# A change to a kernel

A Trainium2 kernel in Tile for eight cores. Each change is traced through the code before it is run; then its result is given, and at the end why.

## The inputs

From the reference program:

~~~python
D_MODEL = 1024
BATCH = 1
SEQ = 1024
DEPTH = 1
DEC_BATCH = 1
DEC_SEQ = 1024
PAST_LEN = 128
HEAD_DIM = 64
N_HEADS_A = D_MODEL // (2 * HEAD_DIM)
N_HEADS_B = D_MODEL // (2 * HEAD_DIM)
N_KV_B = N_HEADS_B // 4
WIDTH_A = N_HEADS_A * HEAD_DIM
WIDTH_B = N_HEADS_B * HEAD_DIM
MIX_WIDTH = WIDTH_A + WIDTH_B
KV_WIDTH_B = N_KV_B * HEAD_DIM
IN_COLS = 3 * WIDTH_A + WIDTH_B + 2 * KV_WIDTH_B
IN_SPLITS = (WIDTH_A, 2 * WIDTH_A, 3 * WIDTH_A, 3 * WIDTH_A + WIDTH_B, 3 * WIDTH_A + WIDTH_B + KV_WIDTH_B)
DILATED_PATTERNS = ((128, 1), (512, 4), (2048, 16))
N_MEM = 256
N_HEADS_MEM = 4
HEAD_DIM_MEM = D_MODEL // N_HEADS_MEM
D_FF = 2816
CONV_W = 3
GRID_W = 64
ROPE_THETA = 10000.0
Q_BLOCK = 128
LN_EPS = 1e-5
RMS_EPS = 1e-6
kernel_name = 'hybrid_dilated_axial_gqa_encoder'
_first_inputs = setup_float32
_narrow_inputs = setup_float32
~~~

The reference program's inputs, by name, type and shape, before any split over the cores:

~~~text
x_prompt: bfloat16 [1, 1024, 1024]
x_sample: bfloat16 [1, 1024, 1024]
mem_prompt: bfloat16 [1, 256, 1024]
mem_sample: bfloat16 [1, 256, 1024]
w_in: bfloat16 [1, 1024, 2304]
q_norm_g: bfloat16 [1, 64]
k_norm_g: bfloat16 [1, 64]
out_norm_a: bfloat16 [1, 512]
out_norm_b: bfloat16 [1, 512]
w_o: bfloat16 [1, 1024, 1024]
ln1_g: bfloat16 [1, 1024]
ln1_b: bfloat16 [1, 1024]
wc_q: bfloat16 [1, 1024, 1024]
wc_k: bfloat16 [1, 1024, 1024]
wc_v: bfloat16 [1, 1024, 1024]
wc_o: bfloat16 [1, 1024, 1024]
ln2_g: bfloat16 [1, 1024]
ln2_b: bfloat16 [1, 1024]
w_up: bfloat16 [1, 1024, 5632]
conv_w: bfloat16 [1, 3, 2816]
conv_b: bfloat16 [1, 2816]
w_down: bfloat16 [1, 2816, 1024]
ln3_g: bfloat16 [1, 1024]
ln3_b: bfloat16 [1, 1024]
~~~

## The kernel

This version passes the check below. Parts that the changes do not touch are left out, as marked.

~~~python
import math
import ml_dtypes
import numpy as np
import concourse.bass as bass
from concourse import mybir
F32 = mybir.dt.float32
BF = mybir.dt.bfloat16
F16 = mybir.dt.float16
ACT = mybir.ActivationFunctionType
ALU = mybir.AluOpType
AX = mybir.AxisListType
GROUP = [list(range(8))]
CORES = ("core_a", "core_b", "hbm")
NEG = -1.0e30
ALPHA = 2.0 ** 0.25
NFF = 22
def input_shard_spec():
    row = (None, CORES, None)
    col = (None, None, CORES)
    return {"wc_k": col, "wc_v": col, "x_prompt": row, "x_sample": row, "mem_prompt": row, "mem_sample": row}
def _rope(pos, dim):
    inv = 10000.0 ** (-np.arange(0, dim, 2, dtype=np.float64) / dim)
    ang = pos[:, None] * inv[None, :]
    return np.cos(ang), np.sin(ang)
def _tables():
    bf = ml_dtypes.bfloat16
# ... lines 27 to 30 left out
    cr, sr = _rope(t // 64, 32)
    cc, sc = _rope(t % 64, 32)
    cb = np.concatenate([cr, cr, cc, cc], 1)
    sb = np.concatenate([sr, -sr, sc, -sc], 1)
    def lay(m):
        return np.ascontiguousarray(m.reshape(8, 128, 64).transpose(1, 0, 2))
    tac, tas = lay(ca).astype(bf), lay(sa).astype(bf)
    tbc, tbs = lay(cb).astype(np.float32), lay(sb).astype(np.float32)
    p = np.arange(128)[:, None]
    x = np.arange(256)[None, :]
    def band(d):
        return np.where(np.abs(d) <= 64, 0.0, NEG)
    ms = np.stack([band(x - p), band(x - 64 - p), band(x - 128 - p)], 1)
    mt = band(64 + p - x)
# ... lines 45 to 47 left out
    for h in range(2):
        jq = 128 * h + p
        cnt = (np.abs(jq - x) <= 64).astype(np.float64) + ((jq - x) % 4 == 0)
        m23.append(np.where(cnt > 0, np.log(np.maximum(cnt, 1)), NEG))
    m23 = np.stack(m23, 1)
    sel = np.zeros((128, 4, 4, 128))
# ... lines 54 to 57 left out
    masks = np.concatenate([ms, mt4, m23], 1).astype(bf)
    return dict(tac=tac, tas=tas, tbc=tbc, tbs=tbs, masks=masks,
                sel=sel.astype(bf), idb=np.eye(128).astype(bf), idh=np.eye(128).astype(np.float16))
def inst(i):
    return getattr(i, "ins", i)
class K:
    def __init__(self, tc, ins, outs):
        self.tc, self.nc, self.ins, self.outs = tc, tc.nc, ins, outs
        self.flip = 0
    def load(self, out, in_):
        return self.nc.sync.dma_start(out=out, in_=in_)
    def evac(self, out, in_, eng=None):
        if eng is None:
            self.flip += 1
            eng = "v" if self.flip % 2 else "s"
        if eng == "v":
            self.nc.vector.tensor_copy(out, in_)
        else:
            self.nc.scalar.copy(out, in_)
    def s2(self):
        return self.ps.tile([128, 1024], F32, name="s2", tag="S2", bufs=2)
    def p1(self, shape, dtype=F32):
        return self.ps.tile(shape, dtype, name="p1", tag="P1", bufs=1)
    def a1(self, shape, dtype=F32):
        return self.ps.tile(shape, dtype, name="a1", tag="A1", bufs=3)
    def consts(self):
        nc, ins = self.nc, self.ins
        tb = _tables()
        cp = self.cp
        self.idb = cp.tile([128, 128], BF, name="idb")
        self.idh = cp.tile([128, 128], F16, name="idh")
        self.load(self.idb[:], nc.inline_tensor(tb["idb"], "c_idb")[:, :])
        self.tb = tb
    def att_consts(self):
        nc, tb, ap = self.nc, self.tb, self.ap
        ins = self.ins
        self.tac = ap.tile([128, 8, 64], BF, name="tac")
        self.tas = ap.tile([128, 8, 64], BF, name="tas")
        cb = ap.tile([128, 8, 64], F32, name="cb", tag="P12", bufs=2)
        sb = ap.tile([128, 8, 64], F32, name="sb", tag="P12", bufs=2)
        self.load(cb[:], nc.inline_tensor(tb["tbc"], "c_tbc")[:, :, :])
        self.load(sb[:], nc.inline_tensor(tb["tbs"], "c_tbs")[:, :, :])
        gb = ap.tile([128, 128], BF, name="gb")
        self.load(gb[:, 0:64], ins["q_norm_g"][0].partition_broadcast(128))
        self.load(gb[:, 64:128], ins["k_norm_g"][0].partition_broadcast(128))
        self.tbc = ap.tile([128, 8, 128], F32, name="tbc")
        self.tbs = ap.tile([128, 8, 128], F32, name="tbs")
        for t, base in ((self.tbc, cb), (self.tbs, sb)):
            for z in range(2):
                c = slice(64 * z, 64 * z + 64)
                nc.vector.scalar_tensor_tensor(t[:, :, c], base[:], (1.0, 8.0)[z], gb[:, c].unsqueeze(1).to_broadcast([128, 8, 64]),
                                               op0=ALU.mult, op1=ALU.mult)
        self.load(self.tac[:], nc.inline_tensor(tb["tac"], "c_tac")[:, :, :])
        self.load(self.tas[:], nc.inline_tensor(tb["tas"], "c_tas")[:, :, :])
        self.load(self.idh[:], nc.inline_tensor(tb["idh"], "c_idh")[:, :])
        self.masks = ap.tile([128, 7, 256], BF, name="masks")
        self.load(self.masks[:], nc.inline_tensor(tb["masks"], "c_masks")[:, :, :])
        self.sel = ap.tile([128, 4, 4, 128], BF, name="sel")
        self.load(self.sel[:], nc.inline_tensor(tb["sel"], "c_sel")[:, :, :, :])
        self.nhalf = self.cp.tile([128, 16], F32, name="nhalf")
        nc.vector.memset(self.nhalf[:], -0.5)
    def load_win(self):
        nc, ins = self.nc, self.ins
        pid = nc.sync.partition_id()
        w = ins["w_in"][0].rearrange("(k p) n -> p k n", p=128)
        self.win = self.ap.tile([128, 8, 384], BF, name="win")
        grp = pid // 4
        offs = [pid * 64, 512 + pid * 64, 1024 + pid * 64, 2176 + grp * 64, 1536 + pid * 64, 2048 + grp * 64]
        for j, o in enumerate(offs):
            self.load(self.win[:, :, 64 * j:64 * j + 64], w[:, :, bass.ds(o, 64)])
    def own_x(self):
        nc, ins, cp = self.nc, self.ins, self.cp
        self.xown = []
        for n in ("x_prompt", "x_sample"):
            xo = cp.tile([128, 1024], BF, name="xown", tag="xo", bufs=2)
            self.load(xo[:], ins[n][0])
            self.xown.append(xo)
    def own_mem(self):
        self.mo = []
        for n in ("mem_prompt", "mem_sample"):
            mo = self.wp.tile([32, 1024], BF, name="mo", tag="x1", bufs=2)
            self.load(mo[:], self.ins[n][0])
            self.mo.append(mo)
    def gather(self, dst, src):
        with self.tc.collective(replica_groups=GROUP, shared_outs=[dst], sems=1) as cc:
            (r,) = cc.sems
            inc = cc.remote_dma_broadcast_einops(dst, src, remote_sem=r, repeat="R p f -> S p R f")
            cc.wait_inc(r, inc, acquire=[dst])
    def transpose_x(self, b):
        nc = self.nc
        xT = self.cp.tile([128, 8, 1024], BF, name="xT", tag="kva" if b == 0 else "wco", bufs=1)
        ps = self.a1([128, 8, 128], BF)
        for k in range(8):
            nc.tensor.transpose(ps[:, k, :], self.xown[b][:, 128 * k:128 * k + 128], self.idb[:])
        own = self.wp.tile([128, 1024], BF, name="xTo", tag="tT", bufs=3)
        self.evac(own[:], ps[:].rearrange("p k t -> p (k t)"), "v")
        self.gather(xT[:], own[:])
        return xT
    def transpose_mem(self):
        nc = self.nc
        ps = self.a1([128, 8, 2, 32], BF)
        for b in range(2):
            for k in range(8):
                nc.tensor.transpose(ps[:, k, b, :], self.mo[b][:, 128 * k:128 * k + 128], self.idb[0:32, 0:32])
        own = self.wp.tile([128, 512], BF, name="mTo", tag="tT", bufs=3)
        self.evac(own[:], ps[:].rearrange("p k b t -> p (k b t)"), "v")
        self.memT = self.cp.tile([128, 8, 512], BF, name="memT", tag="wq", bufs=1)
        self.gather(self.memT[:], own[:])
    def proj_tiles(self, b):
        nc, ap = self.nc, self.ap
        pa = ap.tile([128, 8, 257], BF, name="pa", tag="pa", bufs=2)
        nc.gpsimd.memset(pa[:, :, 256:257], 1.0)
        qkA = ap.tile([128, 8, 128], BF, name="qkA", tag="qkA", bufs=2)
        qkB = ap.tile([128, 8, 128], F16, name="qkB", tag="qkB", bufs=2)
        self.pj.append((pa, qkA, qkB, {}))
    def proj_mm(self, b, i, n):
        nc = self.nc
        pa, _, _, qkfs = self.pj[b]
        h, o = i // 4, i % 4
        if o == 0:
            qkfs[h] = self.ap.tile([128, 4, 128], F32, name="qkf", tag="qkf", bufs=2)
        qkf = qkfs[h]
        p3 = self.s2()[:].rearrange("p (j n) -> p j n", j=2) if n == 2 else self.a1([128, 1, 384])[:]
        for j in range(n):
            for k in range(8):
                nc.tensor.matmul(p3[:, j, 0:384], lhsT=self.xT[b][:, i + j, 128 * k:128 * k + 128],
                                 rhs=self.win[:, k, :], start=(k == 0), stop=(k == 7))
        nc.scalar.copy(qkf[:, o:o + n, :], p3[:, :, 256:384])
        nc.scalar.copy(pa[:, i:i + n, 0:256], p3[:, :, 0:256])
    def rope(self, b, h):
        nc, ap = self.nc, self.ap
        pa, qkA, qkB, qkfs = self.pj[b]
        qkf = qkfs[h]
        i4 = slice(4 * h, 4 * h + 4)
        sq = ap.tile([128, 4, 128], F32, name="sq", tag="sq", bufs=1)
        nc.scalar.activation(sq[:], qkf[:], ACT.Square)
        u = ap.tile([128, 4, 128], F32, name="u", tag="u", bufs=1)
        w = ap.tile([128, 4, 128], F32, name="w", tag="w", bufs=1)
        nc.vector.tensor_tensor(u[:], qkf[:], self.tbc[:, i4, :], op=ALU.mult)
        ss = ap.tile([128, 8], F32, name="ss", tag="ss", bufs=2)
        nc.vector.tensor_reduce(ss[:], sq[:].rearrange("p i (n e) -> p (i n) e", n=2), axis=AX.X, op=ALU.add)
        rs = ap.tile([128, 8], F32, name="rs", tag="rs", bufs=2)
        nc.vector.tensor_scalar(ss[:], ss[:], 64.0e-6, None, op0=ALU.add)
        nc.gpsimd.tensor_tensor(rs[:], ss[:], self.nhalf[:, 0:8], op=ALU.pow)
        nc.vector.tensor_tensor(w[:], qkf[:], self.tbs[:, i4, :], op=ALU.mult)
        v = lambda t: t[:].rearrange("p i (m h e) -> p (i m) h e", m=4, h=2)
        nc.vector.tensor_tensor(v(u)[:, :, 0, :], v(u)[:, :, 0, :], v(w)[:, :, 1, :], op=ALU.add)
        nc.vector.tensor_tensor(v(u)[:, :, 1, :], v(u)[:, :, 1, :], v(w)[:, :, 0, :], op=ALU.add)
        nc.vector.tensor_tensor(qkB[:, i4, :].rearrange("p i (n e) -> p (i n) e", n=2),
                                u[:].rearrange("p i (n e) -> p (i n) e", n=2),
                                rs[:].unsqueeze(2).to_broadcast([128, 8, 64]), op=ALU.mult)
    def rope_a(self, b, h):
        nc, ap = self.nc, self.ap
        pa, qkA, _, _ = self.pj[b]
        i4 = slice(4 * h, 4 * h + 4)
        ua = ap.tile([128, 4, 128], BF, name="ua", tag="ua", bufs=1)
        wa = ap.tile([128, 4, 128], BF, name="wa", tag="wa", bufs=1)
# ... lines 215 to 220 left out
        nc.vector.tensor_tensor(o[:, :, 1, :], va(ua[:])[:, :, 1, :], va(wa[:])[:, :, 0, :], op=ALU.add)
    def qk_trans(self, b, h):
        nc = self.nc
        _, qkA, qkB, _ = self.pj[b]
# ... lines 225 to 234 left out
    def qk_tiles(self):
        nc, ap = self.nc, self.ap
        self.qk = []
        for b in range(2):
            st = []
            for dt, wrap in ((F16, 0), (BF, 64)):
                qT = ap.tile([128, 1024], dt, name="qT", tag="qT%d" % wrap, bufs=2)
                kT = ap.tile([128, 1024 + wrap], dt, name="kT", tag="kT%d" % wrap, bufs=2)
# ... lines 243 to 247 left out
    def neg_half(self, dst, neg, ident, h, strided=False):
        nc = self.nc
        ps = self.a1([65, 512])
        for a in range(4):
            if strided:
                o, n = ps[64:65, a:512:4], 2 * a + h
            else:
                o, n = ps[64:65, 128 * a:128 * a + 128], 4 * h + a
            nc.tensor.matmul(o, lhsT=neg[:, n:n + 1], rhs=ident[:], start=True, stop=True)
        nc.scalar.copy(dst[64:65, 512 * h:512 * h + 512], ps[64:65, :])
    def b_max(self, b, h, a):
        nc, ap = self.nc, self.ap
        qT, kT = self.qk[b][0:2]
        st = self.at[b]
        if a == 0:
            st["m"] = ap.tile([128, 4], F32, name="mB", tag="mB", bufs=2)
            if h == 0:
                st["neg"] = ap.tile([128, 8], F16, name="negB", tag="negB", bufs=2)
        m = st["m"]
        i = 4 * h + a
        ps = self.s2()
# ... lines 269 to 271 left out
        if a % 2 == 1:
            sc = ap.tile([128, 1024], BF, name="sc", tag="sc", bufs=2)
# ... lines 274 to 279 left out
    def b_neg(self, b, h):
        self.neg_half(self.qk[b][0], self.at[b]["neg"], self.idh, h)
    def b_exp(self, b, h, j):
        nc = self.nc
        qT, kT = self.qk[b][0:2]
        if h == 0 and j == 0:
            self.PB[b] = self.cp.tile([128, 8, 1024], BF, name="PB", tag=("wo", "wco")[b], bufs=1)
        ps = self.s2()
        for z in range(2):
            i = 2 * j + z
            nc.tensor.matmul(ps[:, 512 * z:512 * z + 512], lhsT=kT[:, 128 * i:128 * i + 128],
                             rhs=qT[:, 512 * h:512 * h + 512], start=True, stop=True)
        nc.scalar.activation(self.PB[b][:, 2 * j:2 * j + 2, 512 * h:512 * h + 512], ps[:].rearrange("p (z n) -> p z n", z=2), ACT.Exp)
    def b_pv(self, b, h):
# ... lines 294 to 301 left out
        rd = ap.tile([128, 4], F32, name="rdB", tag="rdB", bufs=2)
# ... lines 303 to 305 left out
    def a_max(self, b, g):
        nc, ap = self.nc, self.ap
        qT, kT = self.qk[b][2:4]
        st = self.at[b]
        if g == 0:
            st["mA"] = ap.tile([128, 16], F32, name="mA", tag="mA", bufs=2)
        m = st["mA"]
        junk = ap.tile([128, 256], BF, name="junk", tag="junk", bufs=2)
        ps = self.a1([128, 2, 256])
# ... lines 315 to 330 left out
        if g == 7:
            st["negA"] = neg = ap.tile([128, 16], BF, name="negA", tag="negA", bufs=2)
            nc.vector.tensor_scalar(neg[:], m[:], -1.0, None, op0=ALU.mult)
            st["qT2"] = qT2 = self.wp.tile([128, 1024], BF, name="qT2", tag="x1", bufs=2)
            nc.vector.tensor_copy(qT2[:], qT[:])
    def a_neg(self, b, i):
        st = self.at[b]
        if i < 2:
            self.neg_half(st["qT2"], st["negA"][:, 8:16], self.idb, i, True)
        else:
            self.neg_half(self.qk[b][2], st["negA"][:, 0:8], self.idb, i - 2)
    def a_exp(self, b, g):
        nc, ap, idb, mk = self.nc, self.ap, self.idb, self.masks
        qT, kT = self.qk[b][2:4]
        st = self.at[b]
        if g == 4:
            st["P12"] = ap.tile([128, 16, 256], BF, name="P12", tag="P12", bufs=2)
        qT2 = st["qT2"]
        ps = self.a1([128, 2, 256])
# ... lines 350 to 363 left out
    def a_values(self, b):
        nc, ap, idb = self.nc, self.ap, self.idb
        pa = self.pj[b][0]
        ps = self.a1([128, 8, 64])
# ... lines 368 to 370 left out
        vsh = ap.tile([128, 8, 65], BF, name="vsh", tag="vsh", bufs=2)
        nc.gpsimd.memset(vsh[:, :, 64:65], 1.0)
        self.evac(vsh[:, :, 0:64], ps[:], "s")
        ps = self.a1([128, 8, 64])
# ... lines 375 to 378 left out
        vcl = ap.tile([128, 8, 65], BF, name="vcl", tag="vcl", bufs=2)
# ... lines 380 to 382 left out
    def a_class(self, b, q):
        nc, ap = self.nc, self.ap
        st = self.at[b]
        if q == 0:
            st["oc"] = ap.tile([128, 8, 66], BF, name="oc", tag="oc", bufs=2)
# ... lines 388 to 397 left out
    def a_final(self, b, h):
        nc, ap = self.nc, self.ap
        st, osend = self.at[b], self.osend[b]
        P1, oc, neg, vsh = st["P12"][:, 0:8, :], st["oc"], st["negA"], st["vsh"]
        if 1:
# ... lines 403 to 413 left out
            mn = ap.tile([128, 4], F32, name="mn", tag="mn", bufs=2)
            d = ap.tile([128, 2, 4], F32, name="d", tag="d", bufs=2)
# ... lines 416 to 419 left out
            wt = ap.tile([128, 2, 4], F32, name="wt", tag="wt", bufs=2)
            nc.scalar.activation(wt[:], d[:], ACT.Exp)
            t1 = ap.tile([128, 2, 4, 65], F32, name="t1", tag="t1", bufs=1)
# ... lines 423 to 425 left out
            rd = ap.tile([128, 4], F32, name="rdA", tag="rdA", bufs=2)
# ... lines 427 to 429 left out
    def exchange(self, osend, mix):
        with self.tc.collective(replica_groups=GROUP, shared_outs=[mix[:]], sems=1) as cc:
            (r,) = cc.sems
            inc = cc.remote_dma_broadcast_einops(mix[:], osend[:], remote_sem=r, rearrange="R p S f -> S p R f")
            cc.wait_inc(r, inc, acquire=[mix[:]])
    def mem_load(self):
        ins = self.ins
        self.wkv = self.wp.tile([128, 2, 8, 128], BF, name="wkv", tag="z", bufs=1)
        self.load(self.wkv[:, 0], ins["wc_k"][0].rearrange("(k p) n -> p k n", p=128))
        self.load(self.wkv[:, 1], ins["wc_v"][0].rearrange("(k p) n -> p k n", p=128))
    def mem_kv(self, step):
        nc = self.nc
        memT = self.memT[:].rearrange("p r (k b t) -> p k b r t", k=8, b=2)
        if step == 0:
            self.kva = self.cp.tile([128, 8, 1024], BF, name="kva", tag="kva", bufs=1)
            self.kv = self.wp.tile([128, 1024], BF, name="kv", tag="nat", bufs=3)
            self.vt = self.wp.tile([128, 512], BF, name="vt", tag="nat", bufs=3)
# ... lines 447 to 461 left out
    def transpose8(self, src, dst):
        ps = self.a1([128, 8, 128], BF)
        for k in range(8):
            self.nc.tensor.transpose(ps[:, k, :], src[:, 128 * k:128 * k + 128], self.idb[:])
        self.evac(dst, ps[:], "v")
    def norm_half(self, st, h, x, ps):
        nc, wp = self.nc, self.wp
        if h == 0:
            st["z"] = wp.tile([128, 1024], F32, name="z", tag="z", bufs=1)
            st["bn"] = wp.tile([128, 2, 6], F32, name="st", tag="st", bufs=2)
        hs = slice(512 * h, 512 * h + 512)
        nc.vector.scalar_tensor_tensor(st["z"][:, hs], x[:, hs], ALPHA, ps, op0=ALU.mult, op1=ALU.add)
        nc.vector.bn_stats(st["bn"][:, h, :], st["z"][:, hs])
    def norm_rest(self, st, g, bb, out, done=None):
        nc, wp, z = self.nc, self.wp, st["z"]
        mv = wp.tile([128, 2], F32, name="mv", tag="mv", bufs=2)
        nc.vector.bn_aggr(mv[:], st["bn"][:].rearrange("p a b -> p (a b)"))
        rs = wp.tile([128, 1], F32, name="rsl", tag="rsl", bufs=2)
        nc.vector.tensor_scalar(rs[:], mv[:, 1:2], 1e-5, None, op0=ALU.add)
        nc.gpsimd.tensor_tensor(rs[:], rs[:], self.nhalf[:, 0:1], op=ALU.pow)
        n = wp.tile([128, 1024], BF, name="n", tag="nat", bufs=3)
        for h in range(2):
            hs = slice(512 * h, 512 * h + 512)
            nc.vector.tensor_scalar(n[:, hs], z[:, hs], mv[:, 0:1], rs[:], op0=ALU.subtract, op1=ALU.mult)
            nc.vector.tensor_tensor(n[:, hs], n[:, hs], g[:, hs], op=ALU.mult)
            nc.vector.tensor_tensor(out[:, hs], n[:, hs], bb[:, hs], op=ALU.add)
            if done:
                done(h, hs)
    def row_half(self, aT, w, h):
        ps = self.a1([128, 512])
        for k in range(8):
            self.nc.tensor.matmul(ps[:], lhsT=aT[:, k, :], rhs=w[:, k, 512 * h:512 * h + 512], start=(k == 0), stop=(k == 7))
        return ps[:]
    def tT(self, name):
        return self.wp.tile([128, 8, 128], BF, name=name, tag="tT", bufs=3)
    def nat(self, name, shape=(128, 1024)):
        return self.wp.tile(list(shape), BF, name=name, tag="nat", bufs=3)
    def p_rms(self, b):
        nc, wp, mix, st = self.nc, self.wp, self.mixes[b], self.po[b]
        ss = wp.tile([128, 2], F32, name="ssp", tag="ssp", bufs=2)
        rs = wp.tile([128, 2], F32, name="rsp", tag="rsp", bufs=2)
        jk = self.nat("jk", (128, 8, 64))
        for t in range(2):
            i = nc.scalar.activation(jk[:], mix[:, :, 64 * t:64 * t + 64], ACT.Square, accum_out=ss[:, t:t + 1])
        self.chain = [i] * 3
        nc.vector.tensor_scalar(ss[:], ss[:], 1.0 / 512, 1e-6, op0=ALU.mult, op1=ALU.add)
        nc.gpsimd.tensor_tensor(rs[:], ss[:], self.nhalf[:, 0:2], op=ALU.pow)
        st["rs"] = rs
    def p_scale(self, b):
        nc, mix, st = self.nc, self.mixes[b], self.po[b]
        st["mn"] = mn = self.nat("mn_")
        for t in range(2):
            nc.vector.scalar_tensor_tensor(mn[:, 512 * t:512 * t + 512].rearrange("p (r e) -> p r e", r=8),
                                           mix[:, :, 64 * t:64 * t + 64], st["rs"][:, t:t + 1],
                                           self.gab[:, 512 * t:512 * t + 512].rearrange("p (r e) -> p r e", r=8),
                                           op0=ALU.mult, op1=ALU.mult)
    def p_trans(self, b, src, name):
        st = self.po[b]
        st[name] = self.tT(name)
        self.transpose8(st[src], st[name][:])
    def p_wo(self, b, h):
        st = self.po[b]
        self.norm_half(st, h, self.xown[b], self.row_half(st["mT"], self.wo, h))
    def p_ln1(self, b):
        st = self.po[b]
        st["x1"] = self.wp.tile([128, 1024], BF, name="x1", tag="x1", bufs=2)
        self.norm_rest(st, self.ln["ln1_g"], self.ln["ln1_b"], st["x1"])
    def p_wq(self, b, u):
        nc, st = self.nc, self.po[b]
        if u == 0:
            st["qT"] = self.tT("cqT")
        ps = self.a1([128, 4, 128])
        for j in range(4):
            e = 4 * u + j
            for k in range(8):
                nc.tensor.matmul(ps[:, j, :], lhsT=self.wq[:, k, 128 * e:128 * e + 128], rhs=st["x1T"][:, k, :],
                                 start=(k == 0), stop=(k == 7))
        self.evac(st["qT"][:, 4 * u:4 * u + 4, :], ps[:], "s")
    def p_s(self, b, u):
        nc, wp, st, kva = self.nc, self.wp, self.po[b], self.kva
        if u == 0:
            st["m"] = wp.tile([128, 4], F32, name="mC", tag="mC", bufs=2)
            st["den"] = wp.tile([128, 4], F32, name="denC", tag="denC", bufs=2)
            st["P"] = self.nat("PC", (128, 4, 256))
        m, den, P, qT = st["m"], st["den"], st["P"], st["qT"]
        ps = self.a1([128, 2, 256])
        for j in range(2):
            h = 2 * u + j
            for z in range(2):
                nc.tensor.matmul(ps[:, j, :], lhsT=qT[:, 2 * h + z, :], rhs=kva[:, 2 * h + z, 256 * b:256 * b + 256],
                                 start=(z == 0), stop=(z == 1))
        nc.vector.tensor_reduce(m[:, 2 * u:2 * u + 2], ps[:], axis=AX.X, op=ALU.max)
        nc.vector.tensor_scalar(m[:, 2 * u:2 * u + 2], m[:, 2 * u:2 * u + 2], -1.0 / 16, None, op0=ALU.mult)
        for j in range(2):
            h = 2 * u + j
            nc.scalar.activation(P[:, h, :], ps[:, j, :], ACT.Exp, bias=m[:, h:h + 1], scale=1.0 / 16,
                                 accum_out=den[:, h:h + 1])
    def p_pn(self, b):
        nc, st = self.nc, self.po[b]
        nc.vector.reciprocal(st["den"][:], st["den"][:])
        Pn = self.nat("PnC", (128, 4, 256))
        for h in range(4):
            nc.vector.tensor_scalar(Pn[:, h, :], st["P"][:, h, :], st["den"][:, h:h + 1], None, op0=ALU.mult)
        st["Pn"] = Pn[:].rearrange("p h m -> p (h m)")
        self.p_trans(b, "Pn", "PT")
    def p_pv(self, b, u):
        nc, st, kva = self.nc, self.po[b], self.kva
        if u == 0:
            st["oT"] = self.tT("coT")
        ps = self.a1([128, 4, 128])
        for j in range(4):
            e = 4 * u + j
            for mt in range(2):
                c = 512 + 128 * (2 * b + mt)
                nc.tensor.matmul(ps[:, j, :], lhsT=kva[:, e, c:c + 128], rhs=st["PT"][:, 2 * (e // 2) + mt, :],
                                 start=(mt == 0), stop=(mt == 1))
        self.evac(st["oT"][:, 4 * u:4 * u + 4, :], ps[:], "s")
    def p_wco(self, b, h):
        st = self.po[b]
        self.norm_half(st, h, st["x1"], self.row_half(st["oT"], self.wco, h))
    def p_ln2(self, b):
        st = self.po[b]
        st["x2"] = self.cp.tile([128, 1024], BF, name="x2", tag="xo", bufs=2)
        self.norm_rest(st, self.ln["ln2_g"], self.ln["ln2_b"], st["x2"])
    def p_halo(self, b):
        nc, wp, st = self.nc, self.wp, self.po[b]
        x2T = st["x2T"] = wp.tile([128, 8, 130], BF, name="x2T", tag="mix", bufs=2)
        self.transpose8(st["x2"], x2T[:, :, 1:129])
        he = wp.tile([128, 16], BF, name="he", tag="he", bufs=2)
        nc.vector.tensor_copy(he[:].rearrange("p (k s) -> p k s", s=2), x2T[:, :, 1:129:127])
        hb = self.hb[b]
        with self.tc.collective(replica_groups=GROUP, shared_outs=[hb[:]], sems=1) as cc:
            (r,) = cc.sems
            inc = cc.remote_dma_broadcast_einops(hb[:, 1:9, :], he[:], remote_sem=r, repeat="R p f -> S p R f")
            cc.wait_inc(r, inc, acquire=[hb[:]])
    def p_edges(self, b):
        nc, x2T, pid = self.nc, self.po[b]["x2T"], self.vpid
        h4 = self.hb[b][:].rearrange("p s (k c) -> p s k c", c=2)
        nc.vector.tensor_copy(x2T[:, :, 0:1], h4[:, bass.ds(pid, 1), :, 1:2].rearrange("p s k c -> p (s k) c"))
        nc.vector.tensor_copy(x2T[:, :, 129:130], h4[:, bass.ds(pid + 2, 1), :, 0:1].rearrange("p s k c -> p (s k) c"))
    def load_wup(self):
        ins, fp = self.ins, self.fp
        wu = ins["w_up"][0].rearrange("(k p) n -> p k n", p=128)
        self.wup = []
        for f0 in range(0, NFF, 3):
            n = 128 * min(3, NFF - f0)
            w = fp.tile([128, 8, 2, n], BF, name="wup%d" % f0)
            for z in range(2):
                for k in (0, 4):
                    self.load_after(w[:, k:k + 4, z, :], wu[:, k:k + 4, 2816 * z + 128 * f0:2816 * z + 128 * f0 + n])
            self.wup.append(w)
    def load_after(self, out, in_):
        i = self.load(out, in_)
        q = self.chain
        sync = mybir.DependencyInfo(mybir.DependencyClass.Sync, mybir.DependencyReason.DATA)
        self.tc.add_manual_dep(inst(i), inst(q[-3]).name, sync, reason="load order")
        q.append(i)
    def ffn(self, b, f0):
        nc, st = self.nc, self.po[b]
        x2T = st["x2T"]
        if f0 == 0:
            st["hT"] = self.fp.tile([128, NFF, 128], BF, name="hT", tag="hT", bufs=2)
        hT = st["hT"]
        if 1:
            nf = min(3, NFF - f0)
            w = self.wup[f0 // 3]
            ps = self.s2()
            vp = ps[:, 512:1024].rearrange("p (j t) -> p j t", t=128)
            gp = ps[:, 0:390].rearrange("p (j t) -> p j t", t=130)
            for j in range(nf):
                for k in range(8):
                    nc.tensor.matmul(vp[:, j, :], lhsT=w[:, k, 1, 128 * j:128 * j + 128], rhs=x2T[:, k, 1:129],
                                     start=(k == 0), stop=(k == 7))
            for j in range(nf):
                for k in range(8):
                    nc.tensor.matmul(gp[:, j, :], lhsT=w[:, k, 0, 128 * j:128 * j + 128], rhs=x2T[:, k, :],
                                     start=(k == 0), stop=(k == 7))
            cg = self.fp.tile([128, 3, 128], F32, name="cg", tag="cg", bufs=2)
            for j in range(nf):
                f = f0 + j
                cw = lambda i: self.cw[:, 22 * i + f:22 * i + f + 1]
                nc.scalar.activation(cg[:, j, :], gp[:, j, 1:129], ACT.Identity, bias=cw(3), scale=cw(1))
                nc.vector.scalar_tensor_tensor(cg[:, j, :], gp[:, j, 0:128], cw(0), cg[:, j, :], op0=ALU.mult, op1=ALU.add)
                nc.vector.scalar_tensor_tensor(cg[:, j, :], gp[:, j, 2:130], cw(2), cg[:, j, :], op0=ALU.mult, op1=ALU.add)
            ge = self.fp.tile([128, 3, 128], BF, name="ge", tag="ge", bufs=1)
            nc.scalar.activation(ge[:, 0:nf, :], cg[:, 0:nf, :], ACT.Gelu)
            nc.vector.tensor_tensor(hT[:, f0:f0 + nf, :], ge[:, 0:nf, :], vp[:, 0:nf, :], op=ALU.mult)
    def down(self, b, n):
        st = self.po[b]
        ps = self.p1([128, 512]) if n == 0 else self.a1([128, 512])
        for f in range(NFF):
            self.nc.tensor.matmul(ps[:], lhsT=st["hT"][:, f, :], rhs=self.wdn(f)[:, 512 * n:512 * n + 512],
                                  start=(f == 0), stop=(f == NFF - 1))
        self.norm_half(st, n, st["x2"], ps[:])
    def finish(self, b):
        nc, wp, st = self.nc, self.wp, self.po[b]
        y = wp.tile([128, 1024], BF, name="y", tag="nat", bufs=3)
        out = self.outs[b][0].rearrange("(i p) d -> p i d", p=128)
        yb = self.cp.tile([128, 2, 8, 512], BF, name="ya", tag="kva", bufs=1)
        def send(h, hs):
            ya = yb[:, h]
            with self.tc.collective(replica_groups=GROUP, shared_outs=[ya], sems=1) as cc:
                (r,) = cc.sems
                inc = cc.remote_dma_broadcast_einops(ya, y[:, hs], remote_sem=r, repeat="R p f -> S p R f")
                cc.wait_inc(r, inc, acquire=[ya])
            self.load(out[:, :, hs], ya)
        self.norm_rest(st, self.ln["ln3_g"], self.ln["ln3_b"], y, send)
    def attention(self):
        wp = self.wp
        c = lambda f, *a: (lambda: f(*a))
        run = lambda items: [f() for f in items]
        def weave(*lists):
            n = max(len(l) for l in lists)
            out = []
            for i in range(n):
                for l in lists:
                    lo, hi = len(l) * i // n, len(l) * (i + 1) // n
                    out += l[lo:hi]
            return out
        def head(b):
            m = [c(self.b_max, b, 0, a) for a in range(4)]
            am = [c(self.a_max, b, g) for g in range(2)]
            return [c(self.a_values, b)] + m + am + [c(self.b_neg, b, 0)]
        def mid(b):
            out = []
            for i in range(4):
                out += [c(self.a_max, b, 2 + i), c(self.b_exp, b, 0, i), c(self.b_max, b, 1, i)]
            return out + [c(self.a_max, b, 6), c(self.a_max, b, 7), c(self.b_neg, b, 1)]
        def tail(b):
            out = []
            for i in range(4):
                out += [c(self.b_exp, b, 1, i), c(self.a_neg, b, i)]
            out += [c(self.a_exp, b, 4), c(self.a_exp, b, 5), c(self.b_pv, b, 0), c(self.a_exp, b, 6), c(self.a_exp, b, 7),
                    c(self.a_exp, b, 0), c(self.b_pv, b, 1), c(self.a_class, b, 0), c(self.a_exp, b, 1), c(self.a_class, b, 1),
                    c(self.a_exp, b, 2), c(self.a_exp, b, 3), c(self.a_final, b, 0), c(self.a_final, b, 1), c(self.send, b)]
            return out
        run([c(self.proj_mm, 0, 0, 2), c(self.proj_mm, 0, 2, 2), c(self.rope, 0, 0), c(self.rope_a, 0, 0), c(self.proj_mm, 0, 4, 2),
             c(self.proj_mm, 0, 6, 2), c(self.rope, 0, 1), c(self.rope_a, 0, 1), c(self.proj_mm, 1, 0, 2), c(self.qk_trans, 0, 0),
             c(self.proj_mm, 1, 2, 2), c(self.rope, 1, 0), c(self.proj_mm, 1, 4, 2), c(self.qk_trans, 0, 1), c(self.a_values, 0),
             c(self.rope_a, 1, 0), c(self.proj_mm, 1, 6, 2)])
        run(head(0)[1:])
        late = [c(self.rope, 1, 1), c(self.rope_a, 1, 1), c(self.qk_trans, 1, 0), c(self.qk_trans, 1, 1)]
        mem = [c(self.mem_kv, i) for i in range(4)]
        run(weave(mid(0), late[:2]) + late[2:])
        run(weave(tail(0) + [c(self.load_w, "wo")], head(1) + mem + [c(self.load_w, "wq")]))
        p0 = self.post_steps(0)
        m1 = mid(1)
        run(m1[:6])
        run(weave(m1[6:] + tail(1), p0[:13]))
        run([c(self.load_w, "wco")] + p0[13:])
    def post_steps(self, b):
        c = lambda f, *a: (lambda: f(*a))
        return [c(self.p_rms, b), c(self.p_scale, b), c(self.p_trans, b, "mn", "mT"), c(self.p_wo, b, 0), c(self.p_wo, b, 1),
                c(self.p_ln1, b), c(self.p_trans, b, "x1", "x1T"), c(self.p_wq, b, 0), c(self.p_wq, b, 1),
                c(self.p_s, b, 0), c(self.p_s, b, 1), c(self.p_pn, b), c(self.p_pv, b, 0), c(self.p_pv, b, 1),
                c(self.p_wco, b, 0), c(self.p_wco, b, 1), c(self.p_ln2, b), c(self.p_halo, b)]
    def rest(self):
        c = lambda f, *a: (lambda: f(*a))
        p1 = self.post_steps(1)
        f = [[c(self.p_edges, b)] + [c(self.ffn, b, g) for g in range(0, NFF, 3)] for b in range(2)]
        run = lambda items: [g() for g in items]
        run(p1[:1])
        self.load_wup()
        run(p1[1:3])
        f0 = f[0]
        out = []
        body = p1[3:]
        for i, g in enumerate(body):
            out.append(g)
            if i % 2 == 1 and f0[1:]:
                out += f0[:2] if i == 1 else f0[:1]
                f0 = f0[2:] if i == 1 else f0[1:]
        run(out + f0)
        self.load_wdown()
        d = [[c(self.down, b, 0), c(self.down, b, 1), c(self.finish, b)] for b in range(2)]
        run(f[1][:5] + d[0] + f[1][5:] + d[1])
    def send(self, b):
        mix = self.wp.tile([128, 8, 128], BF, name="mix", tag="mix", bufs=2)
        self.exchange(self.osend[b], mix)
        self.mixes.append(mix)
    def build(self):
        tc, nc, ins = self.tc, self.nc, self.ins
        self.mixes, self.po = [], [{}, {}]
        with tc.sbuf_pool(name="cp", bufs=1) as cp, tc.sbuf_pool(name="wp", bufs=1) as wp, \
                tc.psum_pool(name="ps", bufs=1) as ps_:
            self.cp, self.wp, self.ps = cp, wp, ps_
            self.consts()
            self.hb = []
            for b in range(2):
                hb = cp.tile([128, 10, 16], BF, name="hb%d" % b)
                nc.gpsimd.memset(hb[:], 0.0)
                self.hb.append(hb)
            self.vpid = nc.vector.partition_id()
            with tc.sbuf_pool(name="ap", bufs=1) as ap:
                self.ap = ap
                self.own_x()
                xT0 = self.transpose_x(0)
                self.own_mem()
                self.load_win()
                xT1 = self.transpose_x(1)
                self.transpose_mem()
                self.att_consts()
                self.qk_tiles()
                self.PB, self.pj = {}, []
                self.at = [{}, {}]
                self.xT = [xT0, xT1]
                for b in range(2):
                    self.proj_tiles(b)
                self.osend = [ap.tile([128, 8, 128], BF, name="osend", tag="osend", bufs=2) for b in range(2)]
                self.load_late(("gab",))
                E = mybir.EngineType
                with tc.manual_schedule(engines={E.PE, E.Activation, E.DVE}):
                    self.attention()
                mixes = self.mixes
                self.conv_consts()
            with tc.sbuf_pool(name="fp", bufs=1, reuse_waits="tile") as fp:
                self.fp = fp
                with tc.manual_schedule(engines={E.PE, E.Activation, E.DVE}):
                    self.rest()
    def load_wdown(self):
        nc, cp, ins = self.nc, self.cp, self.ins
        wd = ins["w_down"][0].rearrange("(f p) n -> p f n", p=128)
        parts = {}
        for tag, f0, nf in (("wo", 6, 8), ("wq", 14, 8), ("wco", 0, 6)):
            w = cp.tile([128, 8, 1024], BF, name="wd_" + tag, tag=tag, bufs=1)
            for f in range(0, nf, 2):
                self.load_after(w[:, f:f + 2, :], wd[:, f0 + f:f0 + f + 2, :])
            for f in range(nf):
                parts[f0 + f] = w[:, f, :]
        for n, tg in (("ln3_g", "ln1_g"), ("ln3_b", "ln1_b")):
            t = cp.tile([128, 1024], BF, name=n, tag=tg, bufs=1)
            self.load(t[:], ins[n][0].partition_broadcast(128))
            self.ln[n] = t
        self.wdn = lambda f: parts[f]
    def load_w(self, a):
        n = {"wo": "w_o", "wq": "wc_q", "wco": "wc_o"}[a]
        w = self.cp.tile([128, 8, 1024], BF, name=a, tag=a, bufs=1)
        src = self.ins[n][0].rearrange("(k p) n -> p k n", p=128)
        for k in range(0, 8, 2):
            self.load(w[:, k:k + 2, :], src[:, k:k + 2, :])
        setattr(self, a, w)
    def load_late(self, names):
        nc, cp, ins = self.nc, self.cp, self.ins
        if "gab" not in names:
            return
        self.mem_load()
        self.gab = cp.tile([128, 1024], BF, name="gab")
        self.load(self.gab[:, 0:512], ins["out_norm_a"][0].partition_broadcast(128))
        self.load(self.gab[:, 512:1024], ins["out_norm_b"][0].partition_broadcast(128))
        self.ln = {}
        for n in ("ln1_g", "ln1_b", "ln2_g", "ln2_b"):
            t = cp.tile([128, 1024], BF, name=n, tag=n, bufs=1)
            self.load(t[:], ins[n][0].partition_broadcast(128))
            self.ln[n] = t
    def conv_consts(self):
        nc, cp, ins = self.nc, self.cp, self.ins
        cwn = cp.tile([88, 128], BF, name="cwn")
        self.load(cwn[0:66, :], ins["conv_w"][0].rearrange("w (f p) -> (w f) p", p=128))
        self.load(cwn[66:88, :], ins["conv_b"][0].rearrange("(f p) -> f p", p=128))
        ps = self.a1([128, 88], BF)
        nc.tensor.transpose(ps[:], cwn[:], self.idb[0:88, 0:88])
        self.cw = cp.tile([128, 88], F32, name="cw")
        nc.vector.tensor_copy(self.cw[:], ps[:])
def kernel(tc, ins, outs):
    K(tc, ins, outs).build()
~~~

## The check

Each version is built for the chip and then run in the instruction-level simulator with its race detector on. The run must end, and the outputs must be finite and agree with the reference within bounds. A version can fail by a data race, a semaphore race, a deadlock, NaN or inf, wrong values, a read of memory that it has not written, or a refusal by the build. The simulator fills memory that was never written with NaN and refuses most reads of bytes that still belong to an earlier tile. Tile gives a tile its slot at its first write; tiles of one tag take their slots in the order in which the code first writes them, while other ready work may be reordered; a deadlock over slots is found when the kernel is built.

## Change 1, to the kernel above

~~~diff
--- before.py
+++ after.py
@@ -75,7 +75,7 @@
         else:
             self.nc.scalar.copy(out, in_)
     def s2(self):
-        return self.ps.tile([128, 1024], F32, name="s2", tag="S2", bufs=2)
+        return self.pw.tile([128, 1024], F32, name="s2", tag="S2", bufs=2)
     def p1(self, shape, dtype=F32):
         return self.ps.tile(shape, dtype, name="p1", tag="P1", bufs=1)
     def a1(self, shape, dtype=F32):
@@ -616,36 +616,38 @@
         sync = mybir.DependencyInfo(mybir.DependencyClass.Sync, mybir.DependencyReason.DATA)
         self.tc.add_manual_dep(inst(i), inst(q[-3]).name, sync, reason="load order")
         q.append(i)
-    def ffn(self, b, f0):
+    def f_mm(self, b, f0):
         nc, st = self.nc, self.po[b]
-        x2T = st["x2T"]
+        x2T, w = st["x2T"], self.wup[f0 // 3]
         if f0 == 0:
             st["hT"] = self.fp.tile([128, NFF, 128], BF, name="hT", tag="hT", bufs=2)
-        hT = st["hT"]
-        if 1:
-            nf = min(3, NFF - f0)
-            w = self.wup[f0 // 3]
-            ps = self.s2()
-            vp = ps[:, 512:1024].rearrange("p (j t) -> p j t", t=128)
-            gp = ps[:, 0:390].rearrange("p (j t) -> p j t", t=130)
+        nf = min(3, NFF - f0)
+        gp = self.pw.tile([128, 3, 130], F32, name="gp", tag="G", bufs=2)
+        vp = self.pw.tile([128, 3, 128], F32, name="vp", tag="V", bufs=2)
+        for o, z, xs in ((gp, 0, slice(0, 130)), (vp, 1, slice(1, 129))):
             for j in range(nf):
                 for k in range(8):
-                    nc.tensor.matmul(vp[:, j, :], lhsT=w[:, k, 1, 128 * j:128 * j + 128], rhs=x2T[:, k, 1:129],
+                    nc.tensor.matmul(o[:, j, :], lhsT=w[:, k, z, 128 * j:128 * j + 128], rhs=x2T[:, k, xs],
                                      start=(k == 0), stop=(k == 7))
-            for j in range(nf):
-                for k in range(8):
-                    nc.tensor.matmul(gp[:, j, :], lhsT=w[:, k, 0, 128 * j:128 * j + 128], rhs=x2T[:, k, :],
-                                     start=(k == 0), stop=(k == 7))
-            cg = self.fp.tile([128, 3, 128], F32, name="cg", tag="cg", bufs=2)
-            for j in range(nf):
-                f = f0 + j
-                cw = lambda i: self.cw[:, 22 * i + f:22 * i + f + 1]
-                nc.scalar.activation(cg[:, j, :], gp[:, j, 1:129], ACT.Identity, bias=cw(3), scale=cw(1))
-                nc.vector.scalar_tensor_tensor(cg[:, j, :], gp[:, j, 0:128], cw(0), cg[:, j, :], op0=ALU.mult, op1=ALU.add)
-                nc.vector.scalar_tensor_tensor(cg[:, j, :], gp[:, j, 2:130], cw(2), cg[:, j, :], op0=ALU.mult, op1=ALU.add)
-            ge = self.fp.tile([128, 3, 128], BF, name="ge", tag="ge", bufs=1)
-            nc.scalar.activation(ge[:, 0:nf, :], cg[:, 0:nf, :], ACT.Gelu)
-            nc.vector.tensor_tensor(hT[:, f0:f0 + nf, :], ge[:, 0:nf, :], vp[:, 0:nf, :], op=ALU.mult)
+        st["f", f0] = gp, vp
+    def f_conv(self, b, f0):
+        nc, st = self.nc, self.po[b]
+        gp, vp = st["f", f0]
+        cg = self.fp.tile([128, 3, 128], F32, name="cg", tag="cg", bufs=2)
+        fs = [(j, lambda i, f=f0 + j: self.cw[:, 22 * i + f:22 * i + f + 1]) for j in range(min(3, NFF - f0))]
+        for j, cw in fs:
+            nc.scalar.activation(cg[:, j, :], gp[:, j, 1:129], ACT.Identity, bias=cw(3), scale=cw(1))
+        for i in (0, 2):
+            for j, cw in fs:
+                nc.vector.scalar_tensor_tensor(cg[:, j, :], gp[:, j, i:i + 128], cw(i), cg[:, j, :], op0=ALU.mult, op1=ALU.add)
+        st["f", f0] = cg, vp
+    def f_act(self, b, f0):
+        nc, st = self.nc, self.po[b]
+        cg, vp = st["f", f0]
+        nf = min(3, NFF - f0)
+        ge = self.fp.tile([128, 3, 128], BF, name="ge", tag="ge", bufs=1)
+        nc.scalar.activation(ge[:, 0:nf, :], cg[:, 0:nf, :], ACT.Gelu)
+        nc.vector.tensor_tensor(st["hT"][:, f0:f0 + nf, :], ge[:, 0:nf, :], vp[:, 0:nf, :], op=ALU.mult)
     def down(self, b, n):
         st = self.po[b]
         ps = self.p1([128, 512]) if n == 0 else self.a1([128, 512])
@@ -700,41 +702,42 @@
              c(self.proj_mm, 1, 2, 2), c(self.rope, 1, 0), c(self.proj_mm, 1, 4, 2), c(self.qk_trans, 0, 1), c(self.a_values, 0),
              c(self.rope_a, 1, 0), c(self.proj_mm, 1, 6, 2)])
         run(head(0)[1:])
-        late = [c(self.rope, 1, 1), c(self.rope_a, 1, 1), c(self.qk_trans, 1, 0), c(self.qk_trans, 1, 1)]
+        late = [self.conv_consts, c(self.rope, 1, 1), c(self.rope_a, 1, 1), c(self.qk_trans, 1, 0), c(self.qk_trans, 1, 1)]
         mem = [c(self.mem_kv, i) for i in range(4)]
         run(weave(mid(0), late[:2]) + late[2:])
         run(weave(tail(0) + [c(self.load_w, "wo")], head(1) + mem + [c(self.load_w, "wq")]))
-        p0 = self.post_steps(0)
         m1 = mid(1)
         run(m1[:6])
-        run(weave(m1[6:] + tail(1), p0[:13]))
-        run([c(self.load_w, "wco")] + p0[13:])
-    def post_steps(self, b):
-        c = lambda f, *a: (lambda: f(*a))
-        return [c(self.p_rms, b), c(self.p_scale, b), c(self.p_trans, b, "mn", "mT"), c(self.p_wo, b, 0), c(self.p_wo, b, 1),
-                c(self.p_ln1, b), c(self.p_trans, b, "x1", "x1T"), c(self.p_wq, b, 0), c(self.p_wq, b, 1),
-                c(self.p_s, b, 0), c(self.p_s, b, 1), c(self.p_pn, b), c(self.p_pv, b, 0), c(self.p_pv, b, 1),
-                c(self.p_wco, b, 0), c(self.p_wco, b, 1), c(self.p_ln2, b), c(self.p_halo, b)]
+        run(weave(m1[6:] + tail(1), self.steps("0rms 0sc 0tm 0wo0 0wo1 0ln1 0tx")))
+        self.load_w("wco")
+    def steps(self, text):
+        return [(lambda t=t: self.step(t)) for t in text.split()]
+    def step(self, t):
+        b, n = int(t[0]), t[1:]
+        table = dict(rms=self.p_rms, sc=self.p_scale, ln1=self.p_ln1, pn=self.p_pn, ln2=self.p_ln2, halo=self.p_halo,
+                     edge=self.p_edges, fin=self.finish)
+        if n in table:
+            return table[n](b)
+        if n in ("tm", "tx"):
+            return self.p_trans(b, *(("mn", "mT") if n == "tm" else ("x1", "x1T")))
+        u = int(n[-1])
+        if n[0] == "F":
+            self.f_mm(b, 3 * u)
+            if u:
+                self.f_act(b, 3 * u - 3)
+            self.f_conv(b, 3 * u)
+            if u == 7:
+                self.f_act(b, 3 * u)
+            return
+        dict(wo=self.p_wo, wq=self.p_wq, s=self.p_s, pv=self.p_pv, wco=self.p_wco, d=self.down)[n[:-1]](b, u)
     def rest(self):
-        c = lambda f, *a: (lambda: f(*a))
-        p1 = self.post_steps(1)
-        f = [[c(self.p_edges, b)] + [c(self.ffn, b, g) for g in range(0, NFF, 3)] for b in range(2)]
-        run = lambda items: [g() for g in items]
-        run(p1[:1])
+        run = lambda t: [g() for g in self.steps(t)]
+        run("0wq0 0wq1 1rms")
         self.load_wup()
-        run(p1[1:3])
-        f0 = f[0]
-        out = []
-        body = p1[3:]
-        for i, g in enumerate(body):
-            out.append(g)
-            if i % 2 == 1 and f0[1:]:
-                out += f0[:2] if i == 1 else f0[:1]
-                f0 = f0[2:] if i == 1 else f0[1:]
-        run(out + f0)
+        run("1sc 0s0 0s1 1tm 0pn 1wo0 0pv0 0pv1 1wo1 0wco0 0wco1 1ln1 0ln2 1tx 1wq0 0halo 1wq1 1s0 1s1 0edge "
+            "0F0 1pn 0F1 1pv0 1pv1 1wco0 1wco1 0F2 1ln2 0F3 0F4 1halo 0F5 0F6 1edge 0F7")
         self.load_wdown()
-        d = [[c(self.down, b, 0), c(self.down, b, 1), c(self.finish, b)] for b in range(2)]
-        run(f[1][:5] + d[0] + f[1][5:] + d[1])
+        run("1F0 1F1 1F2 1F3 1F4 1F5 1F6 1F7 0d0 0d1 0fin 1d0 1d1 1fin")
     def send(self, b):
         mix = self.wp.tile([128, 8, 128], BF, name="mix", tag="mix", bufs=2)
         self.exchange(self.osend[b], mix)
@@ -752,8 +755,8 @@
                 nc.gpsimd.memset(hb[:], 0.0)
                 self.hb.append(hb)
             self.vpid = nc.vector.partition_id()
-            with tc.sbuf_pool(name="ap", bufs=1) as ap:
-                self.ap = ap
+            with tc.sbuf_pool(name="ap", bufs=1) as ap, tc.psum_pool(name="pw", bufs=1) as pw:
+                self.ap, self.pw = ap, pw
                 self.own_x()
                 xT0 = self.transpose_x(0)
                 self.own_mem()
@@ -769,13 +772,13 @@
                     self.proj_tiles(b)
                 self.osend = [ap.tile([128, 8, 128], BF, name="osend", tag="osend", bufs=2) for b in range(2)]
                 self.load_late(("gab",))
+                self.cwn_load()
                 E = mybir.EngineType
                 with tc.manual_schedule(engines={E.PE, E.Activation, E.DVE}):
                     self.attention()
-                mixes = self.mixes
-                self.conv_consts()
-            with tc.sbuf_pool(name="fp", bufs=1, reuse_waits="tile") as fp:
-                self.fp = fp
+            with tc.sbuf_pool(name="fp", bufs=1, reuse_waits="tile") as fp, \
+                    tc.psum_pool(name="pf", bufs=1, reuse_waits="tile") as pw:
+                self.fp, self.pw = fp, pw
                 with tc.manual_schedule(engines={E.PE, E.Activation, E.DVE}):
                     self.rest()
     def load_wdown(self):
@@ -814,13 +817,15 @@
             self.load(t[:], ins[n][0].partition_broadcast(128))
             self.ln[n] = t
     def conv_consts(self):
-        nc, cp, ins = self.nc, self.cp, self.ins
-        cwn = cp.tile([88, 128], BF, name="cwn")
-        self.load(cwn[0:66, :], ins["conv_w"][0].rearrange("w (f p) -> (w f) p", p=128))
-        self.load(cwn[66:88, :], ins["conv_b"][0].rearrange("(f p) -> f p", p=128))
+        nc, cp, cwn = self.nc, self.cp, self.cwn
         ps = self.a1([128, 88], BF)
         nc.tensor.transpose(ps[:], cwn[:], self.idb[0:88, 0:88])
         self.cw = cp.tile([128, 88], F32, name="cw")
         nc.vector.tensor_copy(self.cw[:], ps[:])
+    def cwn_load(self):
+        cp, ins = self.cp, self.ins
+        self.cwn = cwn = cp.tile([88, 128], BF, name="cwn")
+        self.load(cwn[0:66, :], ins["conv_w"][0].rearrange("w (f p) -> (w f) p", p=128))
+        self.load(cwn[66:88, :], ins["conv_b"][0].rearrange("(f p) -> f p", p=128))
 def kernel(tc, ins, outs):
     K(tc, ins, outs).build()
~~~

### Trace

1. Hunks in order.
   - `s2()` draws from `self.pw`, tag S2, two slots of 4 KiB.
   - `ffn` splits into `f_mm` (PSUM tags G and V, `bufs=2` each), `f_conv` (cg) and `f_act` (ge, hT).
   - `attention()` puts `conv_consts` into `late`, weaves only seven post steps of batch 0, and loads wco last.
   - `steps`/`step` replace `post_steps`, and `rest()` gets a hand-written order mixing batches 0 and 1. This touches wp tags tT, nat, z, st, x1 and mix, and cp tags xo and kva.
   - `build()` opens PSUM pools `pw` (with ap) and `pf` (with fp), and calls `cwn_load` before attention.
   - `conv_consts` loses its DMAs to `cwn_load`.

2. PSUM space. `ps` keeps P1 (one bank) and A1 (three banks). In attention, S2 is 1024 fp32 = 4096 B, two banks, times two slots: 4 + 4 = 8 banks. In the tail, G is 3·130·4 = 1560 B and V is 1536 B, one bank each, two slots each: again 4 + 4 = 8. The Trainium skill (PSUM) gives 8 banks of 2 KiB, so it fits. Every G or V matmul output stays in one bank.

3. Does splitting gp and vp upset accumulation? Each `o[:, j, :]` group runs k = 0..7 with `start=(k == 0)`, and finishes before the next j starts. Later groups use disjoint columns, so a cleared bit on a finished group loses no data.

4. FFN pipeline. F0: `f_mm(0)`, `f_conv(0)`. F1: `f_mm(3)`, `f_act(0)`, `f_conv(3)`. At F1, vp(0) and vp(3) hold both V slots; `f_act(0)` frees one before F2 asks for a third. gp(0) is finished in `f_conv(0)`. cg(0) is read by `f_act(0)` before `f_conv(3)` writes cg(3), and two slots exist. F7 has nf = 1 and runs its own `f_act(21)`. `st["f", f0]` is set to `gp, vp`, then to `cg, vp`, matching each reader. The lambda binds `f=f0 + j` by default, so every tap gets its own column. This closes.

5. Is cw written before use? `self.cwn_load()` sets `self.cwn` and issues both loads, rows 0–65 and 66–87, before `attention()`. `late[0]` runs `conv_consts` in the weave with `mid(0)`, which writes `self.cw`; the first reader is `0F0`. The identity is loaded in `consts()`. Closed.

6. Does wco have a clean slot? Tag wco holds xT1, then PB[1], then wco. `self.load_w("wco")` now follows the whole of `tail(1)`, so every step that uses PB[1] precedes it. Its reader `0wco0` is in `rest()`. `self.mixes[1]` is set by `send(1)` before `1rms`, and steps resolve lazily. `p_rms(1)` sets `self.chain` before `load_wup()`.

7. Tag tT, three slots. First writes: mT0, x1T0, cqT0, mT1 (`1tm`), PT0 (`0pn`), coT0 (`0pv0`), x1T1 (`1tx`), cqT1, PT1, coT1. mT1 follows `0wo1`, the last reader of mT0. PT0 follows `0wq1`, the last reader of x1T0. coT0 follows `0s1`, the last reader of cqT0. x1T1 follows `1wo1`, the last reader of mT1. Three live at once is the maximum, so tT has no block.

8. Tag nat, three slots. Order: jk0, mn0, n, jk1, mn1, PC0, PnC0, n(`1ln1`), n(`0ln2`), PC1, PnC1, n(`1ln2`). PnC0 follows the end of jk1. n(`1ln1`) follows `1tm`, the last reader of mn1. n(`0ln2`) follows the last read of PC0 in `0pn`. It closes too.

9. Tags x1, xo, mix. x1(1) at `1ln1` can take the slot of qT2(1), which ended in `tail(1)`. x2(0) needs xown[0], last read at `0wo1`; x2(1) needs xown[1], last read at `1wo1`. x2T(0) at `0halo` follows `0sc`, and x2T(1) follows `1sc`. All are free in time.

10. Tag z: `st["z"] = wp.tile([128, 1024], F32, name="z", tag="z", bufs=1)`, allocated in `norm_half` at h == 0. One slot serves both batches, and the diff leaves it unchanged. Can two z tiles be live together in the new order? The string reads `1wo0 0pv0 0pv1 1wo1 0wco0 0wco1 1ln1 0ln2`.
    - `1wo0`: DVE writes z(1), columns 0–511, taking the only slot; z from `0ln1` is finished.
    - `1wo1`: DVE writes z(1), columns 512–1023.
    - `0wco0`: h == 0, so a new z(0) is requested; its first write is DVE `scalar_tensor_tensor(st["z"][:, hs], ...)`. It needs the slot of z(1) to be released.
    - The release of z(1) needs its last reader, the `tensor_scalar(n[:, hs], z[:, hs], ...)` of `norm_rest`, called by `1ln1`, two steps later.

11. Can `1ln1` go first? Its z reads are on `nc.vector`, the same engine as the blocked write. `rest()` runs inside `tc.manual_schedule(engines={E.PE, E.Activation, E.DVE})`, which on its face keeps these engines in the written order, so the DVE write of `0wco0` stands ahead of the reads that would free its slot. The Trainium skill (PSUM) describes the VectorE queue as strict FIFO, so hardware would not overtake either. The wait thus closes on itself: z(0) waits for `1ln1`, and `1ln1` sits behind z(0) on DVE. Only if the scheduler could lift `1ln1` over the stuck instruction would it escape.

12. Did the earlier order have this overlap? Its `post_steps` kept `p_wo`, `p_wo`, `p_ln1` and `p_wco`, `p_wco`, `p_ln2` of one batch together, with only ffn steps between them, and batch 0 had completed them before batch 1 began. Each z was read before the next was requested. The overlap is therefore new.

13. Other z pairs: `1wco0 1wco1 0F2 1ln2` has only an FFN step in between, and F steps use no z. `0d0 0d1 0fin` and `1d0 1d1 1fin` are paired properly. Tag st has two slots, so bn(1) and bn(0) coexist; the block is on z alone.

14. Weighing: PSUM capacity, tT, nat, x1 and the conv constants close. The z overlap is met deterministically at `0wco0`, and a slot deadlock is found when the kernel is built, before any simulated value. The forecast is a deadlock on tag z; the remaining doubt is whether manual scheduling really holds the DVE order.

Verdict before the run: it deadlocks (chance of passing: 7 in 100).

### Result

The version deadlocked.

~~~text
concourse.bass_interp.DeadlockException: Deadlock detected!
Tile ln3_g_2517 (needed by I-2518, InstDMACopy from kernel.py::68) is waiting for a slot of tag 'ln1_g' of pool 'cp' (bufs=1); all of that tag's slots are held by ln1_g_252.
Tile ln3_b_2519 (needed by I-2520, InstDMACopy from kernel.py::68) is waiting for a slot of tag 'ln1_b' of pool 'cp' (bufs=1); all of that tag's slots are held by ln1_b_254.
Tile z_1781 (needed by I-1783, InstTensorScalarPtr from kernel.py::473) is waiting for a slot of tag 'z' (without tag= or offset=, a tile's tag is its name) of pool 'wp' (bufs=1); all of that tag's slots are held by z_1736.
Tile wd_wq_2508 (needed by I-2509, InstDMACopy from kernel.py::68) is waiting for a slot of tag 'wq' of pool 'cp' (bufs=1); all of that tag's slots are held by wq_1114.
If the tiles on a line above must be live at the same time, raise bufs= for their tag or give some of them another tag.
Core 0, ins I-1784, InstBNStats from kernel.py::474 deadlocked waiting for instruction I-1783, InstTensorScalarPtr from kernel.py::473 to complete in instruction I-1784
Core 0, ins I-1794, InstTensorScalarPtr from kernel.py::473 deadlocked waiting for instruction I-1784, InstBNStats from kernel.py::474 to start in instruction I-1794
Core 0, ins I-1795, InstBNStats from kernel.py::474 deadlocked waiting for instruction I-1794, InstTensorScalarPtr from kernel.py::473 to complete in instruction I-1795
Core 0, ins I-1798, InstBNStatsAggregate from kernel.py::478 deadlocked waiting for instruction I-1795, InstBNStats from kernel.py::474 to start in instruction I-1798
Core 0, ins I-1800, InstTensorScalarPtr from kernel.py::480 deadlocked waiting for instruction I-1798, InstBNStatsAggregate from kernel.py::478 to complete in instruction I-1800
Core 0, ins I-1801, InstTensorTensor from kernel.py::481 deadlocked waiting for instruction I-1800, InstTensorScalarPtr from kernel.py::480 to complete in instruction I-1801
[cut]
~~~

## Trying a fix

Steps 10 and 11 found it: `z_1781` is batch 0's z, first written by I-1783 at `0wco0`, and `z_1736` is batch 1's. I-1798, the `bn_aggr` of `1ln1`, stands behind that write. The repair must finish `1ln1` before `0wco0`; the ln3 and `wd_wq` lines are likely consequences.

~~~diff
--- before.py
+++ after.py
@@ -735,5 +735,5 @@
         run("0wq0 0wq1 1rms")
         self.load_wup()
-        run("1sc 0s0 0s1 1tm 0pn 1wo0 0pv0 0pv1 1wo1 0wco0 0wco1 1ln1 0ln2 1tx 1wq0 0halo 1wq1 1s0 1s1 0edge "
+        run("1sc 0s0 0s1 1tm 0pn 1wo0 0pv0 0pv1 1wo1 1ln1 0wco0 0wco1 0ln2 1tx 1wq0 0halo 1wq1 1s0 1s1 0edge "
             "0F0 1pn 0F1 1pv0 1pv1 1wco0 1wco1 0F2 1ln2 0F3 0F4 1halo 0F5 0F6 1edge 0F7")
         self.load_wdown()
~~~

With `1ln1` ahead of `0wco0`, the reads of batch 1's z precede batch 0's request, and `0ln2` ends that z before `1wco0`. The order of first writes in nat, tT, x1 and xo stays the same, and every slot they need ends at an earlier step. No tile grows. The remaining risk is a fault the deadlock hid, such as the reuse of PSUM between `pw` and `pf`, or the wdown loads; neither shows a cycle in the printed code. Chance of passing: 88 in 100.

The patched version passed the check.

The run confirms that moving `1ln1` ahead of `0wco0` removes the deadlock and that nothing behind it fails the check; the patched version was not run on a chip. The patch cures the fault and gives up only the written place of `1ln1` after batch 0's two wco halves. "The repair must finish `1ln1` before `0wco0`" is too strong: `1wo0`, `1wo1` and `1ln1` placed behind `0ln2` would also keep the z tiles apart.

## Why change 1 failed

The rule that decides the case is that a one-slot tag cannot serve a second tile while a read of the first stands behind the second's first write on the same engine. It comes from `bufs=1` on tag z, the manual order of DVE, and the message. The kernel before the change was protected by `run([c(self.load_w, "wco")] + p0[13:])`, which ended batch 0's post steps before `rest()` began those of batch 1.

On a chip. The build stops while the instructions are being ordered, so no program exists and nothing reaches a chip.

The trace in hindsight. Steps 10 and 11 decided it: they found both z tiles live at `0wco0` and the freeing reads queued behind it on DVE. Step 12 is false in "with only ffn steps between them": batch 0's `p_wo`, `p_wo`, `p_ln1` lay in `weave(m1[6:] + tail(1), p0[:13])`, so attention steps stood between them; the conclusion holds.

The first result settles the doubt left in step 14: manual scheduling does hold the DVE order. The pass of the patched version, in which the order of the steps alone differs, bears out that the overlap on z was the block. The finding on z rested on no left-out line; step 6 on `PB[1]` and step 9 on `qT2` lean on left-out lines of `b_pv` and `a_exp`.

To carry over. When a change interleaves two batches by hand under manual scheduling, list each tag that both batches use, whatever its `bufs`, and find for each new tile the tile whose slot it needs. Check that every use of that earlier tile on the engine of the new tile's first write, and every use that waits for later work of that engine, is written before that first write, whichever batch comes first.
